# A change to a kernel

A Trainium2 kernel in Tile. Each change is traced through the code before it is run; then its result is given, and at the end why.

## The inputs

From the reference program:

~~~python
D_MODEL = 1024
BATCH = 1
SEQ = 256
DEPTH = 1
GRID_W = 64
CTX_LEN = 256
HEAD_DIM = 64
ROPE_THETA = 10000.0
NORM_EPS = 1e-6
Q_BLOCK = 128
DIFF_HEADS = 4
DIFF_V_DIM = 2 * HEAD_DIM
DIFF_WIDTH = DIFF_HEADS * DIFF_V_DIM
GQA_Q_HEADS = 8
GQA_KV_HEADS = 2
GQA_GROUP = GQA_Q_HEADS // GQA_KV_HEADS
GQA_WIDTH = GQA_Q_HEADS * HEAD_DIM
MIX_WIDTH = DIFF_WIDTH + GQA_WIDTH
GQA_KV_WIDTH = GQA_KV_HEADS * HEAD_DIM
IN_COLS = 3 * DIFF_WIDTH + GQA_WIDTH + 2 * GQA_KV_WIDTH
_IN_SPLITS = (DIFF_WIDTH, 2 * DIFF_WIDTH, 3 * DIFF_WIDTH,
              3 * DIFF_WIDTH + GQA_WIDTH, 3 * DIFF_WIDTH + GQA_WIDTH + GQA_KV_WIDTH)
PEER_HEADS = 8
PEER_N_KEYS = 128
PEER_N_EXPERTS = PEER_N_KEYS * PEER_N_KEYS
PEER_QUERY_DIM = 256
PEER_HALF = PEER_QUERY_DIM // 2
PEER_TOPK = 16
PEER_CHUNK = 128
CONV_WIDTH = 512
CONV_K = 31
HGRN_HEADS = 4
HGRN_DK = 128
HGRN_DV = 128
HGRN_KW = HGRN_HEADS * HGRN_DK
HGRN_VW = HGRN_HEADS * HGRN_DV
CHUNK = 64
MEM_LEN = 256
XA_HEADS = 4
TOP_K = 2
def setup_inputs(seed=0):
    out = dict(first_inputs(seed))
    for name, value in second_inputs(seed + 1).items():
        if name != "x":
            out[name + "_2"] = value
    return out
def setup_inputs(seed=0):
    import zlib
    import numpy as np
    out = dict(_drawn_inputs(seed))
    spreads = {}
    factors = {'norm1_g': 5.014,
     'norm2_g': 5.535,
     'diff_lq1': 8.0,
     'diff_subln_g': 2.946,
     'gqa_q_norm_g': 8.0,
     'gqa_k_norm_g': 8.0,
     'norm_mix_g_2': 3.256,
     'conv_ln_g_2': 25.837,
     'conv_ln_b_2': 28.834,
     'hgrn_onorm_g_2': 7.222,
     'norm_xa_g_2': 8.0,
     'norm_mem_g_2': 4.026,
     'router_group_b_2': 64.0,
     'router_expert_b_2': 29.304,
     'final_norm_g_2': 7.861,
     'diff_lq2': 2.9,
     'conv_b_2': 8.0,
     'norm_ffn_g_2': 8.0,
     'router_group_w_2': 2.99,
     'router_expert_w_2': 2.887,
     'moe_w_gate_2': 2.777}
    for name, (base, spread) in spreads.items():
        noise = np.random.default_rng([zlib.crc32(name.encode()), seed]).standard_normal(out[name].shape)
        drawn = base * np.exp(spread * noise) if base else spread * noise
        out[name] = jnp.asarray(drawn.astype(out[name].dtype))
    for name, factor in factors.items():
        out[name] = (out[name] * factor).astype(out[name].dtype)
    return out
~~~

## The kernel

This version passes the check below. Parts that the changes do not touch are left out, as marked.

~~~python
# ... lines 1 to 4 stand in the diff
from concourse import mybir
F32 = mybir.dt.float32
F32R = mybir.dt.float32r
U32 = mybir.dt.uint32
I32 = mybir.dt.int32
AF = mybir.ActivationFunctionType
ALU = mybir.AluOpType
AX = mybir.AxisListType
PSUM = bass.MemoryType.PSUM
P = 128
D = 1024
T = 256
EPS = 1e-6
BUDGET0 = 1.7
# ... lines 19 to 25 stand in the diff
    tiles = lambda x: np.ascontiguousarray(x.reshape(2, P, -1).transpose(1, 0, 2))
    a["x"] = tiles(f("x")[0])
    a["ctx"] = tiles(f("ctx")[0])
    a["mem"] = tiles(f("mem_2")[0])
    col = lambda v: v.reshape(-1, P).T
    a["cc"] = np.ascontiguousarray(np.concatenate([col(f("c")[0]), col(f("c_ctx"))], 1))
    cols = [
        ("n1", f("norm1_g")[0]), ("n2", f("norm2_g")[0]), ("nmix", f("norm_mix_g_2")[0]),
        ("nxa", f("norm_xa_g_2")[0]), ("nmem", f("norm_mem_g_2")[0]), ("nffn", f("norm_ffn_g_2")[0]),
# ... lines 35 to 38 left out
    a["cols"] = np.ascontiguousarray(np.concatenate([col(v) for _, v in cols], 1))
    rows = [
        ("subln", f("diff_subln_g")[0]), ("qn", f("gqa_q_norm_g")[0]), ("kn", f("gqa_k_norm_g")[0]),
        ("lq1", f("diff_lq1")[0]), ("lq2", f("diff_lq2")[0]), ("lk1", f("diff_lk1")[0]), ("lk2", f("diff_lk2")[0]),
        ("rgb", f("router_group_b_2")[0]), ("reb", f("router_expert_b_2")[0]),
    ]
    a["rows"] = np.ascontiguousarray(np.concatenate([v for _, v in rows])[None])
    a["fin1"] = np.ascontiguousarray(f("final_norm_g")[None])
    a["fin2"] = np.ascontiguousarray(f("final_norm_g_2")[None])
    bm = f("b_mod")[0]
    a["bmod"] = np.stack([bm, np.zeros_like(bm), bm, np.zeros_like(bm)])
    def wn(w):
        k, n = w.shape
# ... lines 52 to 54 left out
    def wt(w):
# ... lines 56 to 92 left out
    for pos in (n // 64, n % 64):
# ... lines 94 to 110 left out
    comb = np.zeros((4, 2 + P), np.float32)
# ... lines 112 to 116 left out
    roff = off([(k, v.size) for k, v in rows])
    return a, coff, roff
class Build:
    def __init__(self, tc, I, out, coff, roff, dbg=None):
        self.tc, self.nc, self.I, self.out = tc, tc.nc, I, out
        self.coff, self.roff, self.dbg = coff, roff, dbg or {}
        self.n = 0
        self.cap = 64
        self.morehi = 0
        self.nsplit = 2
# ... lines 127 to 129 left out
    def uid(self, s):
        self.n += 1
        return f"{s}_{self.n}"
    def ps(self, tag, shape=(P, 512)):
        return self.psum[tag].tile(list(shape), F32, tag=tag, name=self.uid(tag))
    def tl(self, pool, shape, tag, dt=F32, **k):
        return pool.tile(list(shape), dt, tag=tag, name=self.uid(tag), **k)
    def native(self, w, q):
        return (w, q) in NATIVE
    def raw(self, src):
        w = self.tl(self.stream, (P, 1024), "w")
        self.nc.sync.dma_start(w[:], src)
        return w
# ... lines 143 to 154 stand in the diff
        mm(out, hi, xl, start=False, stop=False)
        mm(out, lo, xh, start=False, stop=stop)
    def lin_t(self, src, nchunk, xt, kt=8):
        per = 8 // kt
        for c in range(nchunk):
            hi, lo = self.chunk(src[c])
            hv = hi.rearrange("p (k n) -> p k n", k=kt)
            lv = lo.rearrange("p (k n) -> p k n", k=kt)
            for m in range(per):
                ps = self.ps("t")
                s = slice(m * P, (m + 1) * P)
# ... lines 166 to 168 left out
                yield c * per + m, ps
    def lin_n(self, srcs, xts, n=512):
        outs = [[self.ps("n") for _ in range(2)] for _ in xts]
        kp = 1024 // n
        nk = len(srcs) * kp
        mm = self.nc.tensor.matmul
        for ci, src in enumerate(srcs):
            hi, lo = self.chunk(src)
            for kk in range(kp):
                k = ci * kp + kk
                s = slice(kk * n, (kk + 1) * n)
                for xt, o in zip(xts, outs):
                    for t in range(2):
                        xh = xt[:, k, t * P:(t + 1) * P]
                        xl = xt[:, k, T + t * P:T + (t + 1) * P]
                        mm(o[t][:, 0:n], xh, hi[:, s], start=k == 0, stop=False)
                        mm(o[t][:, 0:n], xh, lo[:, s], start=False, stop=False)
                        mm(o[t][:, 0:n], xl, hi[:, s], start=False, stop=k == nk - 1)
# ... lines 187 to 192 stand in the diff
    def rstd(self, pool, ss, n, width):
        r = self.tl(pool, (P, n), f"rstd{n}")
        self.rsqrt(r[:], ss, 1.0 / width)
        return r
    def rms_rows(self, pool, x, tag="xn"):
        nc = self.nc
        ss = self.tl(pool, (P, 2), "ss")
        xn = self.tl(pool, (P, 2, D), tag)
        for t in range(2):
            nc.scalar.activation(xn[:, t], x[:, t], AF.Square, accum_out=ss[:, t:t + 1])
        r = self.rstd(pool, ss[:], 2, D)
        for t in range(2):
            nc.vector.tensor_scalar(xn[:, t], x[:, t], r[:, t:t + 1], None, op0=ALU.mult)
        return xn
    def make_xt(self, pool, x, scale=None, bias=None, tag="xt", full=None, xt=None):
        nc = self.nc
        if xt is None:
            xt = self.tl(pool, (P, 8, 2 * T), tag, F32R)
        for kp in range(4):
            ps = self.ps("t")
            for kk in range(2):
                k = 2 * kp + kk
                for t in range(2):
                    nc.tensor.transpose(ps[:, kk * T + t * P:kk * T + (t + 1) * P],
                                        x[:, t, k * P:(k + 1) * P], self.ident[:])
# ... lines 218 to 237 left out
    def softmax_exp(self, pool, ps, n, scale, out):
        nc = self.nc
        m = self.tl(pool, (P, 1), "smm")
        s = self.tl(pool, (P, 1), "sms")
        nc.vector.tensor_reduce(m[:], ps, axis=AX.X, op=ALU.max)
        nc.vector.tensor_scalar(m[:], m[:], -scale, None, op0=ALU.mult)
        nc.scalar.activation(out, ps, AF.Exp, bias=m[:], scale=scale, accum_out=s[:])
        return s
    def run(self):
        tc, nc, I = self.tc, self.nc, self.I
        with ExitStack() as es:
            pool = lambda name, bufs=1, st=es, **k: st.enter_context(
                tc.tile_pool(name=name, bufs=bufs, reuse_waits="tile", **k))
            self.c = pool("const")
            c = self.c
            self.ident = c.tile([P, P], F32, name="ident")
            self.ones = c.tile([P, P], F32, name="ones")
            self.iota = c.tile([P, P], F32, name="iota")
            self.eps = c.tile([P, 1], F32, name="eps")
            ncol = I["cols"].shape[1]
            nrow = I["rows"].shape[1]
            self.cols = c.tile([P, ncol], F32, name="cols")
            self.rows = c.tile([P, nrow], F32, name="rows")
# ... lines 261 to 264 left out
            nc.sync.dma_start(self.cc[:], I["cc"].rearrange("p (a k) -> p a k", a=2))
            self.spill = pool("spill", space=bass.MemoryType.DRAM).tile([P, 7 * D], F32, name="spill")
            self.yctx = es.enter_context(ExitStack())
            with ExitStack() as ab:
                self.xt2 = pool("keepAB", st=ab).tile([P, 8, 2 * T], F32R, name="xt2")
                with ExitStack() as ph:
                    self.phase_a(ph)
                with ExitStack() as ph:
# ... lines 273 to 279 stand in the diff
                self.yctx.close()
# ... lines 281 to 286 stand in the diff
        a, b = self.coff[name]
        return self.cols[:, a:b]
    def row(self, name):
        a, b = self.roff[name]
        return self.rows[:, a:b]
    def phase_a(self, ph):
        tc, nc, I = self.tc, self.nc, self.I
        pool = lambda name, bufs=1, st=ph, **k: st.enter_context(
            tc.tile_pool(name=name, bufs=bufs, reuse_waits="tile", **k))
        a1 = pool("a1")
        a0 = pool("a0", side="right")
        self.psum = {"n": pool("psn", 4, space=PSUM), "t": pool("pst", 3, space=PSUM),
                     "m": pool("psm", 1, space=PSUM)}
        mm = nc.tensor.matmul
        copy = AF.Copy
        early = ExitStack()
        self.nsplit = 4
        self.stream = pool("streamA0", 6, early)
        w2 = pool("workA0", 2, early)
        sc = a1.tile([P, 2, 8], F32, name="sc")
        nc.scalar.activation(sc[:], self.cc[:], AF.Silu)
        self.ln_exp()
        comb = a1.tile([4, 2 + P], F32, name="comb")
# ... lines 310 to 313 left out
        def mod_rows(w2, rows, i):
            for g in (2 * i, 2 * i + 1):
# ... lines 316 to 318 left out
                for q in range(4):
                    hi, lo = self.chunk(I["wmod"][4 * g + q])
# ... lines 321 to 329 left out
        def mod_cols(w2, g, m):
            for h in range(2):
                rows = self.tl(w2, (4, D), "modrows", bufs=1)
# ... lines 333 to 344 left out
        def gate_row(w2, i, g):
            rows = self.tl(w2, (4, D), "modrows", bufs=1)
# ... lines 347 to 352 left out
        def memory():
# ... lines 354 to 360 left out
            for g in range(2):
                po = self.lin_n([I["xv"][4 * g + q] for q in range(4)], [mt])
                for t in range(2):
                    e = self.tl(w2, (P, 512), "kv")
                    nc.scalar.activation(e[:], po[0][t][:], copy)
                    at = 5 * D + t * D + g * 512
# ... lines 367 to 371 left out
        for _ in range(2):
# ... lines 373 to 384 left out
        xn = self.rms_rows(a1, self.x, "o")
# ... lines 386 to 392 left out
        for _ in mods:
            pass
        for _ in kv:
# ... lines 396 to 398 left out
        sc_, bc = scale_of(m1, 1, self.col("n1"), "c1")
        early.close()
        a2 = pool("a2")
        self.nsplit = 3
        self.stream = pool("streamA", 4)
        w2 = pool("workA", 2)
# ... lines 405 to 417 left out
        def head_norm(out, src, nh, gain):
            sq = self.tl(w2, (P, 512), "ropet")
            n = nh * 64
            nc.scalar.activation(sq[:, 0:n], src, AF.Square)
            ss = self.tl(w2, (P, nh), f"hss{nh}")
# ... lines 423 to 437 left out
        gv = a2.tile([P, 4, P], F32, name="gv")
# ... lines 439 to 458 left out
        for t in range(2):
            for i in range(2):
                src = po[i][t]
# ... lines 462 to 483 left out
        a0, _ = self.roff["lq1"]
# ... lines 485 to 553 left out
        for _ in fill:
            pass
        s2, b2 = scale_of(m2, 0, self.col("n2"), "x2")
# ... lines 557 to 567 left out
        xn = self.rms_rows(a1, self.x)
        self.make_xt(w2, xn, s2, b2, xt=self.xt2)
        g2 = self.tl(a2, (P, D), "g1")
        for _ in gate_row(w2, 5, g2):
# ... lines 572 to 574 left out
    def phase_b(self, ph):
        tc, nc, I = self.tc, self.nc, self.I
        def pool(name, bufs=1, st=ph, **k):
            return st.enter_context(tc.tile_pool(name=name, bufs=bufs, reuse_waits="tile", **k))
        mm = nc.tensor.matmul
        copy = AF.Copy
# ... lines 581 to 583 left out
        self.nsplit = 2
        self.morehi = 1
        self.stream = pool("streamB", 3, side="right")
        self.psum = {"n": pool("psyB", 4, self.yctx, space=PSUM), "t": pool("pstB", 2, space=PSUM),
                     "g": pool("psgB", 2, space=PSUM)}
        slots = tp.tile([P, 6, T], F32, name="slots")
        done = {"j": 0, "c": 0}
# ... lines 591 to 726 left out
        routed = 0
# ... lines 728 to 766 left out
    def finish_b(self, y, xn):
        nc, I = self.nc, self.I
        with ExitStack() as st:
            fp = st.enter_context(self.tc.tile_pool(name="fin1", bufs=1, reuse_waits="tile"))
            fin = fp.tile([P, D], F32, name="fin")
# ... lines 772 to 777 left out
            s2 = fp.tile([P, 4], F32, name="s2")
# ... lines 779 to 790 left out
            ss = fp.tile([P, 2, 2], F32, name="ss")
# ... lines 792 to 794 left out
            r1 = fp.tile([P, 2], F32, name="r1")
# ... lines 796 to 811 left out
    def split(self, dst, src, n):
        self.nc.scalar.activation(dst[..., 0:n], src, AF.Copy)
        self.nc.vector.tensor_tensor(dst[..., n:2 * n], src, dst[..., 0:n].bitcast(F32), op=ALU.subtract)
    def mixers(self, ph, xn):
        tc, nc, I = self.tc, self.nc, self.I
        def pool(name, bufs=1, st=ph, **k):
            return st.enter_context(tc.tile_pool(name=name, bufs=bufs, reuse_waits="tile", **k))
        mm = nc.tensor.matmul
        copy = AF.Copy
        c1 = pool("mix")
        w2 = pool("workC", 2)
# ... lines 823 to 829 left out
        a0, _ = self.coff["lb0"]
# ... lines 831 to 839 left out
        big = lambda tag, **k: self.tl(c1, (P, 4, T), tag, **k)
        w2t = lambda g: [I["w2t"][4 * g + i] for i in range(4)]
        kk, lf, qq, cum = big("kk"), big("lf"), big("qq"), big("cum")
        for h, ps in self.lin_t(w2t(0), 4, ht):
# ... lines 844 to 846 left out
        for h, ps in self.lin_t(w2t(1), 4, ht):
# ... lines 848 to 857 left out
        oh = big("oh")
# ... lines 859 to 871 left out
        def recurrence():
# ... lines 873 to 906 left out
            for h in range(4):
                ps = self.ps("h")
                hs = slice(h * P, (h + 1) * P)
# ... lines 910 to 914 left out
            sq, rs = big("lf"), big("kk")
# ... lines 916 to 922 left out
        def convolution():
            acc = ca
            a0, _ = self.coff["cw"]
            b0, _ = self.coff["cb"]
# ... lines 927 to 940 left out
            sq = big("cum")
# ... lines 942 to 977 left out
        for _ in work:
            pass
        nc.scalar.activation(gr[:], gr[:], AF.Silu)
        lg, lbb = self.col("clg"), self.col("clb")
        for h in range(4):
            nc.scalar.activation(ca[:, h], ca[:, h], AF.Silu, scale=lg[:, h:h + 1], bias=lbb[:, h:h + 1])
        nc.vector.scalar_tensor_tensor(oh[:], oh[:], self.col("on"), gr[:], op0=ALU.mult, op1=ALU.mult)
# ... lines 985 to 989 left out
        for m, ps in self.lin_t([I["hwo"][i] for i in range(4)], 4, hx, 4):
            nc.vector.tensor_tensor(sgr[:, m], sgr[:, m], ps[:, 0:T], op=ALU.mult)
        mt = self.tl(c1, (P, 8, 2 * T), "xt", F32R)
        for m, ps in self.lin_t([I["cwo"][i] for i in range(4)], 4, cx, 4):
# ... lines 994 to 998 left out
    def cross(self, ph):
        tc, nc, I = self.tc, self.nc, self.I
        def pool(name, bufs=1, st=ph, **k):
            return st.enter_context(tc.tile_pool(name=name, bufs=bufs, reuse_waits="tile", **k))
        mm = nc.tensor.matmul
        copy = AF.Copy
        c1 = pool("xa")
        w2 = pool("workX", 2)
# ... lines 1007 to 1011 left out
        xn = self.rms_rows(c1, self.x)
        xt = self.make_xt(c1, xn, self.col("nxa"), tag="xt")
        qT = c1.tile([P, 8, T], F32, name="qT")
        for m, ps in self.lin_t(I["xq"], 8, xt):
            nc.scalar.activation(qT[:, m], ps[:, 0:T], copy)
        ot = self.tl(c1, (P, 8, 2 * T), "xt", F32R)
        for h in range(4):
            pT = self.tl(w2, (P, 2, T), "pT")
            for t in range(2):
                ps = self.ps("t")
                ts = slice(t * P, (t + 1) * P)
# ... lines 1023 to 1025 left out
                s = self.softmax_exp(w2, ps[:, 0:T], T, 1.0 / 16, p[:])
                nc.vector.reciprocal(s[:], s[:])
                nc.vector.tensor_scalar(p[:], p[:], s[:], None, op0=ALU.mult)
                pt = self.ps("t")
                for kt in range(2):
                    nc.tensor.transpose(pt[:, kt * P:(kt + 1) * P], p[:, kt * P:(kt + 1) * P], self.ident[:])
                nc.scalar.activation(pT[:, :, ts], pt[:, 0:T].rearrange("p (k n) -> p k n", k=2), copy)
            for i in range(2):
# ... lines 1034 to 1037 left out
                self.split(ot[:, m], ps[:, 0:T], T)
        self.add_rows(I["xo"], ot)
        self.dump("xx", self.x[:])
    def moe(self, ph):
        tc, nc, I = self.tc, self.nc, self.I
        def pool(name, bufs=1, st=ph, **k):
            return st.enter_context(tc.tile_pool(name=name, bufs=bufs, reuse_waits="tile", **k))
        mm = nc.tensor.matmul
# ... lines 1046 to 1283 stand in the diff
    from concourse.bass_utils import run_bass_kernel_spmd
    nc = bacc.Bacc("TRN2", target_bir_lowering=False, num_devices=1)
# ... lines 1286 to 1292 stand in the diff
    return np.ascontiguousarray(y.transpose(1, 0, 2).reshape(1, T, D))
~~~

## The check

Each version is built for the chip and then run in the instruction-level simulator with its race detector on. The run must end, and the outputs must be finite and agree with the reference within bounds. A version can fail by a data race, a semaphore race, a deadlock, NaN or inf, wrong values, a read of memory that it has not written, or a refusal by the build. The simulator fills memory that was never written with NaN and refuses most reads of bytes that still belong to an earlier tile. Tile gives a tile its slot at its first write; tiles of one tag take their slots in the order in which the code first writes them, while other ready work may be reordered; a deadlock over slots is found when the kernel is built.

## Change 1, to the kernel above

~~~diff
--- before.py
+++ after.py
@@ -1,4 +1,4 @@
-import math
+import itertools
 from contextlib import ExitStack
 import numpy as np
 import concourse.bass as bass
@@ -19,7 +19,17 @@
 BUDGET1 = 1.5
 ON_ACT = ((4,1),(3,0))
 PUMP = 1.5
-NATIVE = {("mg", 3), ("mu", 3)}
+STREAM_C = 9
+STREAM_D = 11
+NSPLIT_D = 4
+MORE_D = 1
+XG = 6
+EVERY = 1
+EARLY = 1
+AHEAD = (3, 2)
+LAT = (1, 2, 4, 3, 4, 0, 1)
+MANUAL = {mybir.EngineType.PE, mybir.EngineType.Activation, mybir.EngineType.DVE}
+NATIVE = {("mg", 3)}
 def lay_out(inp):
     a = {}
     f = lambda n: np.asarray(inp[n])
@@ -143,12 +153,16 @@
     def chunk(self, src):
         return self.split_chunk(self.raw(src))
     def split_chunk(self, w):
-        nc = self.nc
+        hi = self.high(w)
+        return hi, self.low(w, hi)
+    def high(self, w):
         hi = self.tl(self.stream, (P, 1024), "hi", F32R, bufs=self.nsplit + self.morehi)
+        self.nc.scalar.activation(hi[:], w[:], AF.Copy)
+        return hi
+    def low(self, w, hi):
         lo = self.tl(self.stream, (P, 1024), "lo", F32R, bufs=self.nsplit)
-        nc.scalar.activation(hi[:], w[:], AF.Copy)
-        nc.vector.tensor_tensor(lo[:], w[:], hi[:].bitcast(F32), op=ALU.subtract)
-        return hi, lo
+        self.nc.vector.tensor_tensor(lo[:], w[:], hi[:].bitcast(F32), op=ALU.subtract)
+        return lo
     def mm3(self, out, hi, lo, xh, xl, start, stop):
         mm = self.nc.tensor.matmul
         mm(out, hi, xh, start=start, stop=False)
@@ -187,6 +201,8 @@
         return outs
     def ln_exp(self):
         self.tc.keep_in_program_order(self.nc.scalar.preload_act_table_set("natural_log_exp_and_others"))
+    def sqrt_set(self):
+        self.tc.keep_in_program_order(self.nc.scalar.preload_act_table_set("sqrt_and_others"))
     def rsqrt(self, out, in_, scale):
         self.nc.scalar.activation(out, in_, AF.Sqrt, scale=scale, bias=self.eps[:])
         self.nc.vector.reciprocal(out, out)
@@ -273,7 +289,8 @@
                     y = self.phase_b(ph)
             self.x = pool("x").tile([P, 2, D], F32, name="x")
             self.nsplit, self.morehi = 3, 0
-            self.stream = pool("streamC", 9)
+            stream = ExitStack()
+            self.stream = pool("streamC", STREAM_C, stream, side="right")
             with ExitStack() as ph:
                 xn = pool("xn1", st=ph).tile([P, 2, D], F32, name="xn1")
                 self.finish_b(y, xn)
@@ -281,6 +298,9 @@
                 self.mixers(ph, xn)
             with ExitStack() as ph:
                 self.cross(ph)
+            stream.close()
+            self.nsplit, self.morehi = NSPLIT_D, MORE_D
+            self.stream = pool("streamD", STREAM_D, side="right")
             with ExitStack() as ph:
                 self.moe(ph)
     def col(self, name):
@@ -1046,238 +1066,313 @@
         copy = AF.Copy
         E, C, GE = 32, self.cap, 4
         c1 = pool("moe")
+        r1 = pool("router")
         w2 = pool("workD", 2)
+        big = pool("slots")
         self.psum = {"t": pool("pstD", 2, space=PSUM), "g": pool("psgD", 2, space=PSUM),
                      "f": pool("psfD", 2, space=PSUM), "d": pool("psdD", 2, space=PSUM)}
+        rw = r1.tile([P, 8, 36], F32, name="rw")
+        nc.gpsimd.dma_start(rw[:], I["rw"])
+        nf = self.tl(self.stream, (P, D), "w")
+        nc.gpsimd.dma_start(nf[:], I["nffn"].to_broadcast([P, D]))
+        tri = r1.tile([P, P], F32, name="tri")
+        nc.gpsimd.dma_start(tri[:], I["tri"])
+        fold = c1.tile([P, P], F32, name="fold")
+        nc.gpsimd.dma_start(fold[:], I["fold"])
         th = c1.tile([P, 2, D], F32R, name="th")
         tlo = c1.tile([P, 2, D], F32R, name="tlo")
         pos = c1.tile([P, 2, E], F32, name="pos")
         comb = c1.tile([P, 2, E], F32, name="comb")
         extra = c1.tile([P, 1], I32, name="extra")
-        fold = c1.tile([P, P], F32, name="fold")
-        nc.gpsimd.dma_start(fold[:], I["fold"])
-        with ExitStack() as rs:
-            r1 = pool("router", 1, rs)
-            nf = r1.tile([P, D], F32, name="nf")
-            nc.gpsimd.dma_start(nf[:], I["nffn"].to_broadcast([P, D]))
-            rw = r1.tile([P, 8, 36], F32, name="rw")
-            nc.gpsimd.dma_start(rw[:], I["rw"])
-            tri = r1.tile([P, P], F32, name="tri")
-            nc.gpsimd.dma_start(tri[:], I["tri"])
-            xn = self.rms_rows(r1, self.x)
+        nc.vector.tensor_tensor(rw[:], rw[:], self.col("nffn").unsqueeze(2).to_broadcast([P, 8, 36]), op=ALU.mult)
+        tT = [self.tl(big, (P, GE, T), "back", bufs=2) for _ in range(2)]
+        for kp in range(4):
+            ps = self.ps("t")
+            for kk in range(2):
+                k = 2 * kp + kk
+                for t in range(2):
+                    nc.tensor.transpose(ps[:, kk * T + t * P:kk * T + (t + 1) * P],
+                                        self.x[:, t, k * P:(k + 1) * P], self.ident[:])
+            nc.scalar.activation(tT[kp // 2][:, 2 * (kp % 2):2 * (kp % 2) + 2],
+                                 ps[:].rearrange("p (k n) -> p k n", k=2), copy)
+        pl = self.ps("f")
+        for t in range(2):
+            for k in range(8):
+                mm(pl[:, 64 * t:64 * t + 36], tT[k // GE][:, k % GE, t * P:(t + 1) * P], rw[:, k], start=k == 0, stop=k == 7)
+        ss = r1.tile([P, 2], F32, name="ss")
+        for t in range(2):
+            nc.scalar.activation(th[:, t].bitcast(F32), self.x[:, t], AF.Square, accum_out=ss[:, t:t + 1])
+        r = self.rstd(r1, ss[:], 2, D)
+        self.ln_exp()
+        tile = lambda name, *shape, dt=F32: r1.tile([P, 2, *shape], dt, name=name)
+        bc = lambda ap, n: ap.unsqueeze(2).to_broadcast([P, 2, n])
+        dve = nc.vector
+        a0, _ = self.roff["rgb"]
+        lg = tile("lg", 36)
+        for t in range(2):
+            dve.scalar_tensor_tensor(lg[:, t], pl[:, 64 * t:64 * t + 36], r[:, t:t + 1], self.rows[:, a0:a0 + 36],
+                                     op0=ALU.mult, op1=ALU.add)
+        def best(p, src, name):
+            m, s = tile(name + "m"), tile(name + "s")
+            n = src.shape[-1]
+            dve.tensor_reduce(m[:], src, axis=AX.X, op=ALU.max)
+            dve.tensor_tensor(p[:, :, 0:n], src, bc(m[:], n), op=ALU.subtract)
+            nc.scalar.activation(p[:, :, 0:n], p[:, :, 0:n], AF.Exp)
+            dve.tensor_reduce(s[:], p[:, :, 0:n], axis=AX.X, op=ALU.add)
+            dve.reciprocal(s[:], s[:])
+            dve.tensor_tensor(p[:, :, 0:n], p[:, :, 0:n], bc(s[:], n), op=ALU.mult)
+            v, i, f = tile(name + "v", 8), tile(name + "i", 8, dt=U32), tile(name + "f", 8)
             for t in range(2):
-                nc.vector.tensor_tensor(xn[:, t], xn[:, t], nf[:], op=ALU.mult)
-            nc.scalar.activation(th[:], xn[:], copy)
-            nc.vector.tensor_tensor(tlo[:], xn[:], th[:].bitcast(F32), op=ALU.subtract)
-            tT = r1.tile([P, 8, T], F32, name="tT")
-            for kp in range(4):
-                ps = self.ps("t")
-                for kk in range(2):
-                    k = 2 * kp + kk
-                    for t in range(2):
-                        nc.tensor.transpose(ps[:, kk * T + t * P:kk * T + (t + 1) * P],
-                                            xn[:, t, k * P:(k + 1) * P], self.ident[:])
-                nc.scalar.activation(tT[:, 2 * kp:2 * kp + 2], ps[:].rearrange("p (k n) -> p k n", k=2), copy)
-            mask = r1.tile([P, 2, E], F32, name="mask")
-            a0, _ = self.roff["rgb"]
+                dve.max(v[:, t], p[:, t])
+                dve.max_index(i[:, t], v[:, t], p[:, t])
+            dve.tensor_copy(f[:], i[:])
+            return v, f
+        pr, ep = tile("pr", 8), tile("ep", 8)
+        dve.memset(pr[:], -1.0)
+        gv, gf = best(pr, lg[:, :, 0:4], "g")
+        gm = tile("gm", 4)
+        el = tile("el", 8)
+        eg = tile("eg", 8, 4)
+        dve.tensor_tensor(gm[:], self.iota[:, 0:4].unsqueeze(1).to_broadcast([P, 2, 4]),
+                          gf[:, :, 0:1].to_broadcast([P, 2, 4]), op=ALU.is_equal)
+        for t in range(2):
+            dve.tensor_tensor(eg[:, t], lg[:, t, 4:36].rearrange("p (g j) -> p j g", g=4),
+                              gm[:, t].unsqueeze(1).to_broadcast([P, 8, 4]), op=ALU.mult)
+        dve.tensor_reduce(el[:], eg[:], axis=AX.X, op=ALU.add)
+        ev, ef = best(ep, el[:], "e")
+        dve.scalar_tensor_tensor(ef[:, :, 0:2], gf[:, :, 0:1].to_broadcast([P, 2, 2]), 8.0, ef[:, :, 0:2],
+                                 op0=ALU.mult, op1=ALU.add)
+        oh2 = tile("oh2", 2, E)
+        mask = tile("mask", E)
+        for t in range(2):
+            dve.tensor_tensor(oh2[:, t], self.iota[:, 0:E].unsqueeze(1).to_broadcast([P, 2, E]),
+                              ef[:, t, 0:2].unsqueeze(2).to_broadcast([P, 2, E]), op=ALU.is_equal)
+        dve.tensor_tensor(mask[:], oh2[:, :, 0], oh2[:, :, 1], op=ALU.add)
+        ps = self.ps("f")
+        mm(ps[:, 0:E], tri[:], mask[:, 0], start=True, stop=True)
+        mm(ps[:, E:2 * E], tri[:], mask[:, 1], start=True, stop=False)
+        mm(ps[:, E:2 * E], self.ones[:], mask[:, 0], start=False, stop=True)
+        mm(ps[:, 2 * E:3 * E], self.ones[:], mask[:, 0], start=True, stop=False)
+        mm(ps[:, 2 * E:3 * E], self.ones[:], mask[:, 1], start=False, stop=True)
+        for t in range(2):
+            tf = tlo[:, t].bitcast(F32)
+            dve.scalar_tensor_tensor(tf, self.x[:, t], r[:, t:t + 1], nf[:], op0=ALU.mult, op1=ALU.mult)
+            nc.scalar.activation(th[:, t], tf, copy)
+            dve.tensor_tensor(tlo[:, t], tf, th[:, t].bitcast(F32), op=ALU.subtract)
+        dve.scalar_tensor_tensor(pos[:], ps[:, 0:2 * E].rearrange("p (t e) -> p t e", t=2), 1.0, mask[:],
+                                 op0=ALU.add, op1=ALU.mult)
+        dve.tensor_scalar(pos[:], pos[:], -1.0, None, op0=ALU.add)
+        def weights():
+            es, wt = tile("es"), tile("wt", 2)
+            dve.tensor_tensor(es[:], ev[:, :, 0], ev[:, :, 1], op=ALU.add)
+            dve.reciprocal(es[:], es[:])
+            dve.tensor_tensor(es[:], es[:], gv[:, :, 0], op=ALU.mult)
+            dve.tensor_tensor(wt[:], ev[:, :, 0:2], bc(es[:], 2), op=ALU.mult)
             for t in range(2):
-                ps = self.ps("t")
-                for k in range(8):
-                    mm(ps[:, 0:36], tT[:, k, t * P:(t + 1) * P], rw[:, k], start=k == 0, stop=k == 7)
-                lg = self.tl(r1, (P, 36), "lg")
-                nc.vector.tensor_tensor(lg[:], ps[:, 0:36], self.rows[:, a0:a0 + 36], op=ALU.add)
-                pr = self.tl(r1, (P, 8), "pr")
-                nc.vector.memset(pr[:], -1.0)
-                s = self.softmax_exp(r1, lg[:, 0:4], 4, 1.0, pr[:, 0:4])
-                nc.vector.reciprocal(s[:], s[:])
-                nc.vector.tensor_scalar(pr[:, 0:4], pr[:, 0:4], s[:], None, op0=ALU.mult)
-                gv = self.tl(r1, (P, 8), "gv")
-                gi = self.tl(r1, (P, 8), "gi", U32)
-                gf = self.tl(r1, (P, 8), "gf")
-                nc.vector.max(gv[:], pr[:])
-                nc.vector.max_index(gi[:], gv[:], pr[:])
-                nc.vector.tensor_copy(gf[:], gi[:])
-                gm = self.tl(r1, (P, 4), "gm")
-                nc.vector.tensor_scalar(gm[:], self.iota[:, 0:4], gf[:, 0:1], None, op0=ALU.is_equal)
-                el = self.tl(r1, (P, 8), "el")
-                nc.vector.tensor_scalar(el[:], lg[:, 4:12], gm[:, 0:1], None, op0=ALU.mult)
-                for g in range(1, 4):
-                    nc.vector.scalar_tensor_tensor(el[:], lg[:, 4 + 8 * g:12 + 8 * g], gm[:, g:g + 1], el[:],
-                                                   op0=ALU.mult, op1=ALU.add)
-                ep = self.tl(r1, (P, 8), "ep")
-                s = self.softmax_exp(r1, el[:], 8, 1.0, ep[:])
-                nc.vector.reciprocal(s[:], s[:])
-                nc.vector.tensor_scalar(ep[:], ep[:], s[:], None, op0=ALU.mult)
-                ev = self.tl(r1, (P, 8), "ev")
-                ei = self.tl(r1, (P, 8), "ei", U32)
-                ef = self.tl(r1, (P, 8), "ef")
-                nc.vector.max(ev[:], ep[:])
-                nc.vector.max_index(ei[:], ev[:], ep[:])
-                nc.vector.tensor_copy(ef[:], ei[:])
-                es = self.tl(r1, (P, 1), "es")
-                wt = self.tl(r1, (P, 2), "wt")
-                nc.vector.tensor_tensor(es[:], ev[:, 0:1], ev[:, 1:2], op=ALU.add)
-                nc.vector.reciprocal(es[:], es[:])
-                nc.vector.tensor_scalar(wt[:], ev[:, 0:2], es[:], gv[:, 0:1], op0=ALU.mult, op1=ALU.mult)
-                nc.vector.tensor_scalar(gf[:, 0:1], gf[:, 0:1], 8.0, None, op0=ALU.mult)
-                nc.vector.tensor_scalar(ef[:, 0:2], ef[:, 0:2], gf[:, 0:1], None, op0=ALU.add)
-                oh = self.tl(r1, (P, 2, E), "oh")
-                for i in range(2):
-                    nc.vector.tensor_scalar(oh[:, i], self.iota[:, 0:E], ef[:, i:i + 1], None, op0=ALU.is_equal)
-                nc.vector.tensor_tensor(mask[:, t], oh[:, 0], oh[:, 1], op=ALU.add)
-                nc.vector.tensor_scalar(comb[:, t], oh[:, 0], wt[:, 0:1], None, op0=ALU.mult)
-                nc.vector.scalar_tensor_tensor(comb[:, t], oh[:, 1], wt[:, 1:2], comb[:, t], op0=ALU.mult, op1=ALU.add)
-            ps = self.ps("t")
-            mm(ps[:, 0:E], tri[:], mask[:, 0], start=True, stop=True)
-            mm(ps[:, E:2 * E], tri[:], mask[:, 1], start=True, stop=False)
-            mm(ps[:, E:2 * E], self.ones[:], mask[:, 0], start=False, stop=True)
-            mm(ps[:, 2 * E:3 * E], self.ones[:], mask[:, 0], start=True, stop=False)
-            mm(ps[:, 2 * E:3 * E], self.ones[:], mask[:, 1], start=False, stop=True)
-            nc.vector.scalar_tensor_tensor(pos[:], ps[:, 0:2 * E].rearrange("p (t e) -> p t e", t=2), 1.0, mask[:],
-                                           op0=ALU.add, op1=ALU.mult)
-            nc.vector.tensor_scalar(pos[:], pos[:], -1.0, None, op0=ALU.add)
+                dve.tensor_tensor(oh2[:, t], oh2[:, t], wt[:, t].unsqueeze(2).to_broadcast([P, 2, E]), op=ALU.mult)
+            dve.tensor_tensor(comb[:], oh2[:, :, 0], oh2[:, :, 1], op=ALU.add)
             mx = r1.tile([P, 1], F32, name="mx")
-            nc.vector.tensor_reduce(mx[:], ps[:, 2 * E:3 * E], axis=AX.X, op=ALU.max)
-            nc.vector.tensor_scalar(mx[:], mx[:], -1.0, None, op0=ALU.add)
-            nc.vector.tensor_copy(extra[:], mx[:])
-            nc.vector.tensor_scalar(extra[:], extra[:], C.bit_length() - 1, None, op0=ALU.arith_shift_right)
+            dve.tensor_reduce(mx[:], ps[:, 2 * E:3 * E], axis=AX.X, op=ALU.max)
+            dve.tensor_scalar(mx[:], mx[:], -1.0, None, op0=ALU.add)
+            dve.tensor_copy(extra[:], mx[:])
+            dve.tensor_scalar(extra[:], extra[:], C.bit_length() - 1, None, op0=ALU.arith_shift_right)
             self.dump("combw", comb[:])
             self.dump("pos", pos[:])
-        big = pool("slots")
-        def round_():
-            sel = self.tl(big, (P, 2, E, 64), "sel", F32R)
-            wr = self.tl(big, (P, E, 64), "wr")
-            for t in range(2):
-                nc.vector.tensor_tensor(sel[:, t], pos[:, t].unsqueeze(2).to_broadcast([P, E, 64]),
-                                        self.iota[:, 0:64].unsqueeze(1).to_broadcast([P, E, 64]), op=ALU.is_equal)
-            if C < 64:
-                for t in range(2):
-                    nc.vector.memset(sel[:, t, :, C:].bitcast(F32), 0.0)
-            for g in range(4):
-                es = slice(8 * g, 8 * g + 8)
-                ps = self.ps("t")
-                for t in range(2):
-                    sw = self.tl(w2, (P, 8, 64), "sw")
-                    nc.vector.tensor_tensor(sw[:], sel[:, t, es].bitcast(F32),
-                                            comb[:, t, es].unsqueeze(2).to_broadcast([P, 8, 64]), op=ALU.mult)
-                    mm(ps[:], self.ones[:], sw[:].rearrange("p e s -> p (e s)"), start=t == 0, stop=t == 1)
-                nc.scalar.activation(wr[:, es], ps[:].rearrange("p (e s) -> p e s", e=8), copy)
+        NX = XG
+        def round_(first):
+            xg = self.tl(big, (P, 8, NX, 2, 64), "xg", F32R)
+            routed = {}
             def gather(g):
                 es = slice(GE * g, GE * g + GE)
-                xg = self.tl(big, (P, 8, GE, 2, 64), "xg", F32R, bufs=2)
+                sel = self.tl(w2, (P, 2, GE, 64), "sel", F32R)
+                for t in range(2):
+                    nc.vector.tensor_tensor(sel[:, t], pos[:, t, es].unsqueeze(2).to_broadcast([P, GE, 64]),
+                                            self.iota[:, 0:64].unsqueeze(1).to_broadcast([P, GE, 64]), op=ALU.is_equal)
+                    if C < 64:
+                        nc.vector.memset(sel[:, t, :, C:].bitcast(F32), 0.0)
+                yield
                 for k in range(8):
                     ps = self.ps("t")
                     ks = slice(k * P, (k + 1) * P)
                     for i, src in enumerate((th, tlo)):
                         for t in range(2):
                             mm(ps[:, i * 256:(i + 1) * 256], src[:, t, ks],
-                               sel[:, t, es].rearrange("p e s -> p (e s)"), start=t == 0, stop=t == 1)
+                               sel[:, t].rearrange("p e s -> p (e s)"), start=t == 0, stop=t == 1)
                     v = ps[:].rearrange("p (i e s) -> p e i s", i=2, e=GE)
-                    nc.scalar.activation(xg[:, k], v, copy)
+                    yield
+                    e0 = 0
+                    while e0 < GE:
+                        at = (GE * g + e0) % NX
+                        n = min(GE - e0, NX - at)
+                        nc.scalar.activation(xg[:, k, at:at + n], v[:, e0:e0 + n], copy)
+                        e0 += n
+                if first and g == 0:
+                    weights()
                 back = self.tl(big, (P, GE, T), "back", F32R, bufs=2)
                 for e in range(GE):
                     s2 = self.tl(w2, (P, 2, 2, 64), "s2")
-                    nc.vector.tensor_copy(s2[:], sel[:, :, GE * g + e].bitcast(F32).unsqueeze(2).to_broadcast([P, 2, 2, 64]))
+                    nc.vector.tensor_copy(s2[:], sel[:, :, e].bitcast(F32).unsqueeze(2).to_broadcast([P, 2, 2, 64]))
+                    yield
                     ps = self.ps("t")
                     for t in range(2):
                         nc.tensor.transpose(ps[:, t * P:(t + 1) * P], s2[:, t].rearrange("p i s -> p (i s)"), self.ident[:])
+                    yield
                     nc.scalar.activation(back[:, e], ps[:, 0:T], copy)
-                return xg, back
-            def product(out, st, src, native, cols_, first, last):
-                if native:
-                    w = self.raw(src)
-                    parts = [w]
-                else:
-                    parts = self.split_chunk(self.raw(src))
-                for kk, st_ in enumerate(st):
-                    for i, o in enumerate(out):
-                        s = cols_(kk, i)
-                        for pi, p in enumerate(parts):
-                            f0, l0 = first and kk == 0 and pi == 0, last and kk == len(st) - 1 and pi == len(parts) - 1
-                            mm(o[:], st_.bitcast(F32) if native else st_, p[:, s], start=f0, stop=l0)
-            def enter(e, xg):
-                hs = []
-                for w in ("mg", "mu"):
-                    ps = self.ps("g")
-                    for q in range(4):
-                        st = [xg[:, 2 * q + kk, e % GE].rearrange("p i s -> p (i s)") for kk in range(2)]
-                        product([ps], st, I[w][e, q], self.native(w, q), lambda kk, i: slice(kk * 512, (kk + 1) * 512),
-                                q == 0, q == 3)
-                    h = self.tl(w2, (P, 512), "h" + w)
-                    nc.scalar.activation(h[:], ps[:], copy)
-                    hs.append(h)
-                return hs
-            def middle(e, hs):
-                fs = []
-                for h in hs:
-                    pf = self.ps("f")
-                    for m in range(4):
-                        mm(pf[:, m * P:(m + 1) * P], h[:, m * P:(m + 1) * P], fold[:], start=True, stop=True)
-                    fs.append(pf[:].rearrange("p (m i s) -> p m i s", m=4, i=2)[:, :, 0])
-                sg = self.tl(w2, (P, 4, 64), "sg")
-                nc.scalar.activation(sg[:], fs[0], AF.Silu)
-                nc.vector.tensor_tensor(sg[:], sg[:], fs[1], op=ALU.mult)
-                nc.vector.tensor_tensor(sg[:], sg[:], wr[:, e].unsqueeze(1).to_broadcast([P, 4, 64]), op=ALU.mult)
-                hT = self.tl(w2, (P, 4, 2 * 64), "hT", F32R)
-                self.split(hT[:], sg[:], 64)
-                return hT
-            def leave(e, hT, oh, ol):
-                pd = [self.ps("d") for _ in range(2)]
-                for k in range(4):
-                    product(pd, [hT[:, k]], I["md"][e, k], self.native("md", k),
-                            lambda kk, i: slice(i * 512, (i + 1) * 512), k == 0, k == 3)
-                ei = e % GE
-                for h in range(2):
-                    s = slice(h * 512, (h + 1) * 512)
-                    nc.scalar.activation(oh[:, ei, s], pd[h][:], copy)
-                    nc.vector.tensor_tensor(ol[:, ei, s], pd[h][:], oh[:, ei, s].bitcast(F32), op=ALU.subtract)
-            def combine(back, oh, ol):
+                sws = []
+                for t in range(2):
+                    sw = self.tl(w2, (P, GE, 64), "sw")
+                    nc.vector.tensor_tensor(sw[:], sel[:, t].bitcast(F32),
+                                            comb[:, t, es].unsqueeze(2).to_broadcast([P, GE, 64]), op=ALU.mult)
+                    sws.append(sw[:].rearrange("p e s -> p (e s)"))
+                yield
+                ps = self.ps("t")
+                for t in range(2):
+                    mm(ps[:, 0:256], self.ones[:], sws[t], start=t == 0, stop=t == 1)
+                yield
+                wr = self.tl(w2, (P, GE, 64), "wr")
+                nc.scalar.activation(wr[:], ps[:, 0:256].rearrange("p (e s) -> p e s", e=GE), copy)
+                routed[g] = wr, back
+            def combine(back, some):
+                oh, ol = outs
                 for t in range(2):
                     for h in range(2):
                         s = slice(h * 512, (h + 1) * 512)
                         ps = self.ps("t")
-                        for ei in range(GE):
+                        for ei in some:
                             st = back[:, ei, t * P:(t + 1) * P]
-                            mm(ps[:], st, oh[:, ei, s], start=ei == 0, stop=False)
-                            mm(ps[:], st, ol[:, ei, s], start=False, stop=ei == GE - 1)
+                            mm(ps[:], st, oh[:, ei, s], start=ei == some[0], stop=False)
+                            mm(ps[:], st, ol[:, ei, s], start=False, stop=ei == some[-1])
+                            yield
                         nc.vector.tensor_tensor(self.x[:, t, s], self.x[:, t, s], ps[:], op=ALU.add)
-            nxt = gather(0)
-            pend = None
-            for e in range(E + 1):
-                if e < E:
-                    if e % GE == 0:
-                        xg, back = nxt
-                    hs = enter(e, xg)
-                if e % GE == 2 and e + GE < E:
-                    nxt = gather(e // GE + 1)
-                if pend is not None:
-                    pe, hT, bk = pend
-                    if pe % GE == 0:
-                        oh = self.tl(big, (P, GE, D), "oh", F32R)
-                        ol = self.tl(big, (P, GE, D), "ol", F32R)
-                    leave(pe, hT, oh, ol)
-                if e < E:
-                    hT = middle(e, hs)
-                if pend is not None and pe % GE == GE - 1:
-                    combine(bk, oh, ol)
-                pend = (e, hT, back)
-        round_()
+            order = [(w, i, q) for e in range(E + 1) for w, i in (("mg", e), ("mu", e), ("md", e - 1))
+                     if 0 <= i < E for q in range(4)]
+            ready, due, beside, count = [], [], [], itertools.count()
+            def later(n, fn):
+                due.append((len(done) + n, next(count), fn))
+            done = []
+            def ahead(n):
+                while len(ready) < min(n + AHEAD[0] + 1, len(order)):
+                    w, e, q = order[len(ready)]
+                    raw = self.raw(I[w][e, q])
+                    ready.append([raw] if (w, q) in NATIVE else [raw, self.high(raw)])
+                for r in ready[max(0, n - 1):n + AHEAD[1] + 1]:
+                    if len(r) == 2:
+                        r.append(self.low(*r))
+            def rate(n):
+                if not beside:
+                    return 0
+                if beside[0].__name__ == "combine":
+                    return 2 if e < E else 3
+                return n % EVERY == 0
+            def product(out, st, rows, first, last):
+                n = len(done)
+                for d in sorted(d for d in due if d[0] <= n):
+                    due.remove(d)
+                    d[2]()
+                ahead(n)
+                parts = ready[n]
+                native = len(parts) == 1
+                parts = parts[1:] or parts
+                for kk, st_ in enumerate(st):
+                    for i, o in enumerate(out):
+                        s = slice((kk if rows else i) * 512, (kk if rows else i) * 512 + 512)
+                        for pi, p in enumerate(parts):
+                            mm(o[:], st_.bitcast(F32) if native else st_, p[:, s], start=first and kk == 0 and pi == 0,
+                               stop=last and kk == len(st) - 1 and pi == len(parts) - 1)
+                done.append(n)
+                for _ in range(rate(n)):
+                    while beside and next(beside[0], done) is done:
+                        beside.pop(0)
+            def enter(e, wr):
+                hT = self.tl(w2, (P, 4, 2 * 64), "hT", F32R)
+                sg = self.tl(w2, (P, 4, 64), "sg")
+                pf = []
+                def fold_(h):
+                    p = self.ps("f")
+                    for m in range(4):
+                        mm(p[:, m * P:(m + 1) * P], h[:, m * P:(m + 1) * P], fold[:], start=True, stop=True)
+                    pf.append(p[:].rearrange("p (m i s) -> p m i s", m=4, i=2)[:, :, 0])
+                def gate():
+                    nc.vector.tensor_tensor(sg[:], sg[:], pf[1], op=ALU.mult)
+                    nc.vector.tensor_tensor(sg[:], sg[:], wr[:, e % GE].unsqueeze(1).to_broadcast([P, 4, 64]), op=ALU.mult)
+                for w in ("mg", "mu"):
+                    ps = self.ps("g")
+                    for q in range(4):
+                        st = [xg[:, 2 * q + kk, e % NX].rearrange("p i s -> p (i s)") for kk in range(2)]
+                        product([ps], st, True, q == 0, q == 3)
+                    h = self.tl(w2, (P, 512), "h" + w, bufs=1)
+                    later(LAT[0], lambda h=h, ps=ps: nc.scalar.activation(h[:], ps[:], copy))
+                    later(LAT[1], lambda h=h: fold_(h))
+                    if w == "mg":
+                        later(LAT[2], lambda: nc.scalar.activation(sg[:], pf[0], AF.Silu))
+                later(LAT[3], gate)
+                later(LAT[4], lambda: self.split(hT[:], sg[:], 64))
+                return hT
+            outs = []
+            def leave(e, hT):
+                pd = [self.ps("d") for _ in range(2)]
+                for k in range(4):
+                    product(pd, [hT[:, k]], False, k == 0, k == 3)
+                def out(h):
+                    if e % GE == 0 and h == 0:
+                        assert all(b.__name__ != "combine" for b in beside)
+                        outs[:] = [self.tl(big, (P, GE, D), n, F32R) for n in ("oh", "ol")]
+                    oh, ol = outs
+                    s = slice(h * 512, (h + 1) * 512)
+                    nc.scalar.activation(oh[:, e % GE, s], pd[h][:], copy)
+                    nc.vector.tensor_tensor(ol[:, e % GE, s], pd[h][:], oh[:, e % GE, s].bitcast(F32), op=ALU.subtract)
+                later(LAT[5], lambda: out(0))
+                later(LAT[6], lambda: out(1))
+            def flush():
+                while due:
+                    d = min(due)
+                    due.remove(d)
+                    d[2]()
+                for b in beside:
+                    for _ in b:
+                        pass
+                beside.clear()
+            for _ in gather(0):
+                pass
+            with tc.manual_schedule(engines=MANUAL):
+                pend = None
+                for e in range(E + 1):
+                    if e < E:
+                        if e % GE == 0:
+                            assert e // GE in routed
+                            wr, back = routed[e // GE]
+                        hT = enter(e, wr)
+                        if e % GE == EARLY and e + GE < E:
+                            beside.append(gather(e // GE + 1))
+                    if pend is not None:
+                        pe, hp, bk = pend
+                        leave(pe, hp)
+                        some = {E - 3: range(GE - 2), E - 2: [GE - 2]}.get(pe, range(GE) if pe % GE == GE - 1 else None)
+                        if some and e < E:
+                            later(LAT[6], lambda bk=bk, some=some: beside.append(combine(bk, some)))
+                    if e < E:
+                        pend = (e, hT, back)
+                flush()
+                for _ in combine(bk, [GE - 1]):
+                    pass
+        round_(True)
+        fin = self.tl(self.stream, (P, D), "w")
+        nc.gpsimd.dma_start(fin[:], I["fin2"].to_broadcast([P, D]))
         n = nc.values_load(extra[0:1, 0:1], min_val=0, max_val=T // C,
                            skip_runtime_bounds_check_because="a count of at most 256 tokens, shifted")
         with tc.For_i(0, n):
             nc.vector.tensor_scalar(pos[:], pos[:], float(-C), None, op0=ALU.add)
-            round_()
+            round_(False)
         self.dump("xf", self.x[:])
-        fin = self.tl(big, (P, D), "wr")
-        nc.gpsimd.dma_start(fin[:], I["fin2"].to_broadcast([P, D]))
-        xn = self.tl(big, (P, 2, D), "sel")
+        self.sqrt_set()
+        xn = self.tl(big, (P, 2, D), "oh")
         ss = c1.tile([P, 2], F32, name="ssf")
         for t in range(2):
             nc.scalar.activation(xn[:, t], self.x[:, t], AF.Square, accum_out=ss[:, t:t + 1])
         r = self.rstd(c1, ss[:], 2, D)
         for t in range(2):
             nc.vector.scalar_tensor_tensor(xn[:, t], self.x[:, t], r[:, t:t + 1], fin[:], op0=ALU.mult, op1=ALU.mult)
-        nc.sync.dma_start(self.out, xn[:])
+            nc.sync.dma_start(self.out[:, t], xn[:, t])
 def kernel(**inputs):
     import concourse.bacc as bacc
     import concourse.tile as tile
@@ -1286,7 +1381,7 @@
     arrays, coff, roff = lay_out(inputs)
     I = {n: nc.dram_tensor(n, a.shape, F32, kind="ExternalInput").ap() for n, a in arrays.items()}
     out = nc.dram_tensor("out", (P, 2, D), F32, kind="ExternalOutput").ap()
-    with tile.TileContext(nc) as tc:
+    with tile.TileContext(nc, schedule_with_timeline_sim=True) as tc:
         Build(tc, I, out, coff, roff).run()
     r = run_bass_kernel_spmd(nc, [arrays], core_ids=[0])
     y = np.asarray(r.results[0]["out"])
~~~

### Trace

1. Hunks in order.
- Imports: `math` is replaced by `itertools`.
- Constants: `STREAM_C`, `STREAM_D = 11`, `NSPLIT_D = 4`, `MORE_D = 1`, `XG = 6`, `AHEAD`, `LAT`, `MANUAL`; `NATIVE` loses `("mu", 3)`.
- `split_chunk` is cut into `high` and `low`; tags `hi`, `lo`.
- New `sqrt_set`.
- `streamC` moves to the right side and closes after `cross`; new `streamD` (`w` 11 slots, `hi` 5, `lo` 4).
- `moe` router: logits from raw `self.x`, `rw` scaled; `nf` takes tag `w`, `tT` tag `back`; Square scratch in `th`; `pl` and the count `ps` take tag `f`.
- `round_`: one `xg` ring of 6 experts, generators `gather` and `combine`, deferred work through `later`, `manual_schedule`.
- Tail: `fin` takes tag `w` before the `For_i`; `xn` takes tag `oh`; two output DMAs.
- `TileContext` gains `schedule_with_timeline_sim=True`.

2. `math`: no printed line uses it; any use in left-out lines cannot be seen.

3. SBUF in `moe`, KiB per partition. `streamD`: (11+5+4)×4 = 80. `c1`: `th` 8, `tlo` 8, about 1 more = 17. `r1`: `rw` 1.1, `tri` 0.5, `oh2` 0.5, small tiles, about 4. `w2` at two slots: `sel` 4, `s2` 2, `sw` 2, `wr` 2, `hT` 4, `sg` 2, plus `hmg` 2 and `hmu` 2 = 20. `big`: `back` 8, `xg` 8×6×128×4 B = 24, `oh` 16, `ol` 16 = 64. `x` 8. Sum 193, plus 1.5 for `ident`, `ones`, `iota` and small `cols`, `rows`. The Trainium skill, "SBUF — State Buffer", gives about 208 usable, so over 10 remain. PSUM is 2+2+2+2 = 8 banks, unchanged.

4. Router algebra. Old logits were (x·r·nf)@rw + b. New: `rw *= col("nffn")` per partition and chunk k, then `pl * r + rows`. The two are equal. `pl` holds two groups in one bank, columns 0:36 then 64:100, and the first is finished before the second `start`. The Trainium skill, "PSUM — Partial Sum Buffer", says such a start clears bits and leaves data, so both survive. `eg` with `"p (g j) -> p j g"` times `gm`, reduced over g, reproduces the old sum. `pr[:, :, 4:8]` comes from the memset; `ep` is written whole by `best`.

5. Is an F32R tile now written under another type? `activation(th[:, t].bitcast(F32), ..., AF.Square)` and `tf = tlo[:, t].bitcast(F32)` write plain fp32 into tiles that later feed float32r matmuls. Both are fully rewritten afterwards: `activation(th[:, t], tf, copy)` and `tensor_tensor(tlo[:, t], tf, th...)`, the latter an exact in-place overlap. The values the matmuls read are therefore the rounded ones. Whether the build objects to the earlier fp32 writers, the Trainium skill does not say; this stays a refusal risk.

6. Slots before the experts. `tT` takes both `back` slots and its last readers are the `pl` matmuls, ahead of `back` of `gather(0)`. Tag `f`: `pl` is released after `lg`; the count `ps` is last read in `weights()`, called inside `gather(0)` before any `fold_`. `comb` is written there before `sw` reads it. `nf` is last read by the `tf` lines.

7. Chunk numbering. `order` is mg0, mu0, then mg e, mu e, md e−1. For e ≥ 1 iteration e starts at n0 = 12e−4. `ahead(n)` loads to n+3 and splits `lo` to n+2. Live `hi`: n..n+3, four of five slots; `lo`: three of four. The new `hi` for n+3 replaces n−2, whose matmuls are already emitted. `low` appends a third entry, so it runs once per chunk; `parts[1:]` gives hi, lo.

8. Deferred work for expert e: `hmg` copy at n0+5, fold at n0+6, Silu at n0+8; `hmu` copy at n0+9, fold n0+10, `gate` n0+11, split n0+12. `leave(e)` runs at n0+20..23, after the split. Ties sort by `count`. Silu reads `pf[0]` after n0+6, `gate` reads `pf[1]` after n0+10. The `g` slot of mg e is reused at n0+12, after its copy. `out(0)` runs at the next product, `out(1)` one later; up to e = 29 the `d` slots are rewritten eight products on. For e = 31 (n0 = 368) the split is due at 380, the first product of `leave(31)`, and due items run before its matmuls. Expert 0 has n0 = 0 and `leave(0)` at 16, after the split at 12.

9. Does the `xg` ring overwrite a live expert? `gather(1)` is appended at done = 16 and steps once per product. Step 1 (n=16) builds `sel`; steps 3 to 10 (n=18..25) copy k = 0..7. Experts 4,5,6,7 go to slots 4,5,0,1. Experts 0 and 1 finished reading `xg` at n=15. Experts 2 and 3 sit in slots 2,3, untouched. `gather(2)`: experts 8..11 to slots 2,3,4,5, appended after `enter(5)`, so 4 and 5 are done and 6,7 sit in 0,1. `gather(3)`: 12..15 to 0..3, after expert 9; 10,11 sit in 4,5. The ring holds.

10. Does `gather` finish in time? Yields: 1 + 8 + 8 + 2 = 19, so step 20 sets `routed`. For g=1 that is n=35, before e=4 at 44. Is `combine` in its way? `combine(0)` is appended at n=57 (`leave(3)` ends at done = 56), after `out(1)` by count order. At rate 2 it takes 16 steps over n=57..64 and ends on the first step of n=65. `gather(2)` was appended at done = 64 and takes the second step of 65, when `enter(5)` is complete. It ends near n=84, before e=8 at 92. The `t` tiles are then not interleaved between two generators, and each `t` tile's reader is emitted before the second-next allocation. `out(0)` for expert 4 runs at n=68, after the combine was popped, so the assert holds and `oh` is released. `back` for g=2 takes the slot of back 0, last read at n=64.

11. Last group. pe=29: `combine(range(2))` appended at 369, 8 steps, done by 373. pe=30: `combine([2])` appended at 381, rate 3, reading only `oh[:, 2]`. pe=31 has e = E, so it is skipped; `flush` runs `out(0)`, `out(1)`, then `combine(bk, [3])`. Each expert is added once. `hT` and `wr` use two slots with the older reader emitted first: `hT` e+2 is first written at n0+36, `wr` g+2 long after group g.

12. Does `fin` starve tag `w` in the loop? It is written after `round_(True)` and read after the loop, holding one of 11 slots while `round_(False)` is built with four raw tiles live. Ten slots remain in the pool. How the builder rotates a tag across a held tile inside `For_i` is not in the printed lines. `xn` under `oh` is 8 KiB in a 16 KiB slot, written after the last combine.

13. Weighing. No printed line yields a certain fault: ring slots, deferred timings, asserts and space all close. The open risks are build-side: fp32 writers of F32R tiles (step 5), then `fin` held across the loop (step 12). The riskiest new access is the `xg` ring copy, closed by `if e % GE == EARLY` appending the gather only after `enter(e)`. The forecast is a pass.

Verdict before the run: it passes the check (chance of passing: 62 in 100).

### Result

The version deadlocked.

~~~text
DeadlockException: Deadlock detected!
Tile w_4625_21374 (needed by I-21270, BassTileLoopBlock from kernel.py::1363) is waiting for a slot of tag 'w' of pool 'streamD' (bufs=11); only 1 of that tag's slots is held (by w_4598_21261), but this control-flow block can't start until as many are free as its body uses.
If the tiles on a line above must be live at the same time, raise bufs= for their tag or give some of them another tag.
  line 1384, in kernel: with tile.TileContext(nc, schedule_with_timeline_sim=True) as tc:
~~~

## Trying a fix

Tile w_4625_21374, needed by the loop block, waits because w_4598_21261 holds one slot of tag 'w' in 'streamD'. That holder is `fin`: `self.tl(self.stream, (P, D), "w")` writes it before `tc.For_i(0, n)`, and its only reads follow the loop. One `round_(False)` emits 32 x 12 = 384 raw chunks, so its body uses all 11 slots. The block needs 11 free before it starts, while `fin` leaves ten until after it ends: a cycle. Step 12 left this open. The change set it off by moving `fin` from tag 'wr' after the loop. The repair can give `fin` storage that the body never allocates; a tile in `c1` keeps the early load. Raising `STREAM_D` would only raise the body's need too. `nf`, also tag 'w', is last read before the loop.

~~~diff
--- before.py
+++ after.py
@@ -1357,5 +1357,5 @@
                     pass
         round_(True)
-        fin = self.tl(self.stream, (P, D), "w")
+        fin = c1.tile([P, D], F32, name="fin2")
         nc.gpsimd.dma_start(fin[:], I["fin2"].to_broadcast([P, D]))
         n = nc.values_load(extra[0:1, 0:1], min_val=0, max_val=T // C,
~~~

No tile of tag 'w' now lives across the loop, so all 11 slots can come free. `c1` grows by 4 KiB: step 3's 193 becomes 197, against about 201 by the same count in the passing version, with the same constants. The other body tags hold nothing that is read after the loop. What remains is a fault that the deadlock hid, such as the early fp32 writes into F32R tiles, or a race in the manual schedule. Chance of passing: 77 in 100.

The patched version was refused by the build.

~~~text
DOES NOT COMPILE: [INTERNAL_ERROR] [NCC_INLA001] Unhandled exception with message: === BIR verification failed ===
Reason: Instruction output is consumed by FP32r matmult I-15616 but is not rounded to FP32r
Instruction: I-15540
Opcode: Activation
Instruction Source: (Activation: I-15540)Source Kernel "kernel:"File "kernel.py",line 1104
Output index: 0
Argument AP:
Access Pattern: [[2048,128],[1,1024]]
Offset: 0
Memory Location: {th_15490}@SB<0,29888>(128x8192)#Internal DebugInfo: <th_15490||[128, 2, 1024]>
[cut]
~~~

### A second try, on top of the first

The first fault is gone: the slot deadlock no longer shows, and the back end now reports one that it hid. Activation I-15540 at line 1104 writes [1,1024] elements of `th_15490`, which FP32r matmul I-15616 consumes, without rounding; the message is then cut. That line is the Square into `th[:, t].bitcast(F32)`. The later rounded `activation(th[:, t], tf, copy)` does not excuse the earlier plain write to the same tile, which `gather` feeds to matmuls. The change introduced it by using `th` as scratch; step 5 named the risk. `tf = tlo[:, t].bitcast(F32)` is the same slip. Both can go to plain F32 scratch outside these tiles. Rounding `tf` itself would lose the low part. Tag 'w' of `streamD` offers 4 KiB F32 slots at no added space.

~~~diff
--- before.py
+++ after.py
@@ -1102,5 +1102,6 @@
         ss = r1.tile([P, 2], F32, name="ss")
         for t in range(2):
-            nc.scalar.activation(th[:, t].bitcast(F32), self.x[:, t], AF.Square, accum_out=ss[:, t:t + 1])
+            sq = self.tl(self.stream, (P, D), "w")
+            nc.scalar.activation(sq[:], self.x[:, t], AF.Square, accum_out=ss[:, t:t + 1])
         r = self.rstd(r1, ss[:], 2, D)
         self.ln_exp()
@@ -1156,5 +1157,5 @@
         mm(ps[:, 2 * E:3 * E], self.ones[:], mask[:, 1], start=False, stop=True)
         for t in range(2):
-            tf = tlo[:, t].bitcast(F32)
+            tf = self.tl(self.stream, (P, D), "w")[:]
             dve.scalar_tensor_tensor(tf, self.x[:, t], r[:, t:t + 1], nf[:], op0=ALU.mult, op1=ALU.mult)
             nc.scalar.activation(th[:, t], tf, copy)
~~~

Every write to `th` and `tlo` now has F32R output: the copy rounds `tf`, and the subtract writes the remainder from separate F32 storage, so the values stay the same. With `nf`, at most five of 11 'w' slots are live, and all five end before the loop. No space is added. The remaining risk is another unrounded writer behind the cut message, or a race or wrong value that only the simulator shows. Chance of passing: 84 in 100.

The patched version passed the check.

The passing run confirms both storage moves: `fin` off tag `w` and the two fp32 scratch writes off `th` and `tlo`. The patch cures both faults for the check, and keeps the early load of `fin`, at 4 KiB more in `c1`. Writing `fin` after the loop would mend the deadlock too. The `tlo` half was not tested alone, and the patched version was not run on a chip.

## Why change 1 failed

The first rule comes from the message: a loop block does not start until as many slots of a tag are free as its body uses. A tile that is written before `tc.For_i(0, n)` and read after it must therefore stay out of any tag whose slots cannot hold both that tile and what the body uses; here the body uses all 11. Before the change `fin` took tag `wr` only after the loop.

The second rule comes from the second message: an output that an FP32r matmul consumes must be rounded to FP32r. The refusal named the Square's write although `activation(th[:, t], tf, copy)` rewrites the same elements with rounding, so the full rewrite in step 5 did not satisfy the build. Before the change the squares and the scaled rows went into `xn`, a plain F32 tile of `rms_rows`, and `th` and `tlo` were written only as F32R.

On a chip. The build stops while the instructions are being ordered, so no program exists and nothing reaches a chip.

The trace in hindsight. Step 12 asked the right question, "Does `fin` starve tag `w` in the loop?", and stopped at "Ten slots remain in the pool." It counted the four raw tiles live at once, not the slots through which the body cycles. It admitted that the builder's handling was unknown, yet step 13 ranked this risk second and forecast a pass. Step 13's "No printed line yields a certain fault" is false: the line that puts `fin` in tag `w` before the `For_i` makes this deadlock. The removed lines of the diff were a warning: they wrote `fin` only after the loop.

Step 5's refusal risk, ranked first, came true once the deadlock was gone. The step was right that the matmuls read rounded values, and the build refused all the same. Two named build risks, each with a line in the diff behind it, should have weighed more than a 62 in 100 forecast allows.

Step 10 holds a small slip: at n=65 the `while` loop pops the finished `combine` and advances `gather(2)` in the same first step, so `gather(2)` takes both steps of n=65, then one per product. Its step 20 falls at n=83, still before e=8 at 92.

To carry over. When a tile is moved ahead of a `For_i` and read after it, check whether the loop body allocates tiles of the same tag. Where the body itself does not use the held tiles, the block needs as many slots free at entry as its body uses, so the build deadlocks when the tiles held until after the loop and the body's slots together exceed `bufs`. If the body uses all `bufs` slots, one such held tile is enough. And do not borrow an F32R tile as plain fp32 scratch when FP32r matmuls read it later: a rounded rewrite afterwards does not satisfy the build.
